# A change to a kernel

A Trainium2 kernel in raw Bass. Each change is traced through the code before it is run; then its result is given, and at the end why.

## The inputs

From the reference program:

~~~python
D_MODEL = 1024
BATCH = 1
SEQ = 512
DEPTH = 1
DEC_BATCH = 8
DEC_SEQ = 8
PAST_LEN = 4096
PAGE_SIZE = 128
EPS = 1e-6
D_FF = ((8 * D_MODEL // 3 + 127) // 128) * 128
GLA_WIDTH = D_MODEL // 2
GLA_HEADS = 4
GLA_DV = GLA_WIDTH // GLA_HEADS
GLA_DK = GLA_DV // 2
GLA_QK_WIDTH = GLA_HEADS * GLA_DK
GLA_GATE_RANK = 16
GLA_TAU = 16.0
GLA_CHUNK = 16
S5_WIDTH = D_MODEL - GLA_WIDTH
S5_P = 16
S5_GROUPS = S5_WIDTH // S5_P
S5_N = 64
S5_DT_MIN = 0.001
S5_DT_MAX = 0.1
MIX_WIDTH = GLA_WIDTH + S5_WIDTH
CROSS_HEADS = 4
CROSS_DH = D_MODEL // CROSS_HEADS
MEM_LEN = 256
IN_SIZES = (GLA_QK_WIDTH, GLA_QK_WIDTH, GLA_WIDTH, GLA_GATE_RANK, GLA_WIDTH, S5_WIDTH)
IN_WIDTH = sum(IN_SIZES)
SPLIT_POINTS = tuple(int(s) for s in np.cumsum(IN_SIZES)[:-1])
kernel_name = "hymba_gla_s5_macaron_decode_step"
~~~

The reference program's inputs, by name, type and shape:

~~~text
x_prompt: float32 [1, 512, 1024]
x_sample: float32 [8, 8, 1024]
state_gla: float32 [1, 8, 4, 64, 128]
state_s5_re: float32 [1, 8, 32, 64]
state_s5_im: float32 [1, 8, 32, 64]
cache_mem_k: float32 [1, 8, 256, 4, 256]
cache_mem_v: float32 [1, 8, 256, 4, 256]
mem_prompt: float32 [1, 256, 1024]
g_ffn1: float32 [1, 1024]
w_ffn1_gu: float32 [1, 1024, 5632]
w_ffn1_down: float32 [1, 2816, 1024]
g_mix: float32 [1, 1024]
w_in: float32 [1, 1024, 2064]
w_gla_gate: float32 [1, 16, 256]
b_gla_gate: float32 [1, 256]
g_gla_out: float32 [1, 128]
s5_lambda_re: float32 [1, 32, 64]
s5_lambda_im: float32 [1, 32, 64]
s5_log_dt: float32 [1, 32]
s5_b_re: float32 [1, 32, 64, 16]
s5_b_im: float32 [1, 32, 64, 16]
s5_c_re: float32 [1, 32, 16, 64]
s5_c_im: float32 [1, 32, 16, 64]
s5_d: float32 [1, 32, 16]
s5_w_glu: float32 [1, 32, 16, 16]
s5_b_glu: float32 [1, 32, 16]
w_out: float32 [1, 1024, 1024]
g_cross: float32 [1, 1024]
g_mem: float32 [1, 1024]
w_cq: float32 [1, 1024, 1024]
w_ckv: float32 [1, 1024, 2048]
w_co: float32 [1, 1024, 1024]
g_ffn2: float32 [1, 1024]
w_ffn2_gu: float32 [1, 1024, 5632]
w_ffn2_down: float32 [1, 2816, 1024]
g_final: float32 [1024]
~~~

## The kernel

This version passes the check below. Parts that the changes do not touch are left out, as marked.

~~~python
import math
from contextlib import ExitStack
import concourse.bass as bass
from concourse import mybir
F32 = mybir.dt.float32
F32R = mybir.dt.float32r
I32 = mybir.dt.int32
ALU = mybir.AluOpType
ACT = mybir.ActivationFunctionType
AX = mybir.AxisListType.X
P = 128
D = 1024
KD = D // P
TP, NB, BT = 512, 8, 8
TS = NB * BT
T = TP + TS
TH = T // 2
NT = (T + P - 1) // P
F = 2816
FT = F // P
FGROUPS = (8, 8, 6)
# ... lines 22 to 32 left out
CD = 256
# ... lines 34 to 42 left out
def hymba_kernel(nc, A, O, consts):
    with ExitStack() as ctx:
# ... lines 45 to 50 left out
        def S(name):
            if name not in sems:
                sems[name] = ctx.enter_context(nc.semaphore(name))
            return sems[name]
# ... lines 55 to 61 left out
        eps = sb("eps", [P, 1])
# ... lines 63 to 65 left out
        xh = sb("xh", [P, KD, T], F32R)
        xl = sb("xl", [P, KD, T], F32R)
# ... lines 68 to 75 left out
        R = sb("R", [P, T])
        gua = sb("gua", [P, 3, T])
        gs, us, act = (gua[:, i, :] for i in range(3))
# ... lines 79 to 82 left out
        MM = AR[:, 16 * T:16 * T + MW]
# ... lines 84 to 94 left out
        def bank(b, *dims, at=0, rows=P):
            n = 1
            for d in dims:
                n *= d
            v = PS[0:rows, :, :].rearrange("p b n -> p (b n)")[:, b * 512 + at:b * 512 + at + n]
            if len(dims) == 1:
                return v
            names = "abcd"[:len(dims)]
            return v.rearrange(f"p ({' '.join(names)}) -> p {' '.join(names)}",
                               **{k: d for k, d in zip(names[1:], dims[1:])})
# ... lines 105 to 167 left out
        VT = view(MM, 2048, 2, D)
# ... lines 169 to 171 left out
        mnat = view(MM, 2048, 2, D)
        msq = view(MM, 0, D)
# ... lines 174 to 176 left out
        KB = [view(Hs, 2048 * i, 2, D) for i in range(4)]
        KB += [view(Xs, 4096, 2, D), view(Xs, 6144, 2, D), KB[0], KB[1]]
        VB = [KB[2], KB[3], KB[4], KB[5], view(MM, 0, 2, D), view(MM, 2048, 2, D), view(AR, 2048, 2, D), KB[4]]
# ... lines 180 to 184 left out
        attd = view(Xs, 1552, 16)
        ppd = view(Xs, 8192, 2, M)
        qz = view(MM, 8192, KD, NB, 4 * BT)
        PTz = view(AR, 0, 2, H, NB, 4 * BT)
# ... lines 189 to 195 stand in the diff
        kept = [view(acc, 0, 2, TH), view(cst, C_SCAN + 15 * G, 2, TH)]
        sum3 = view(MM, 10240, HK, P)
        sums124 = bank(4, 3, HK * P)
        e1, e2, e4, e5 = (sq[:, i // 2, i % 2 * TH:i % 2 * TH + TH] for i in range(4))
        A11, A12, S1, S2, S4, A22, S3 = range(7)
        def operand(v, j, low):
            if j >= A22:
                return (xl if low else xh)[:, 0:HK, TH + P * (j - A22):TH + P * (j - A22 + 1)]
            return view(ARr, 16 * T + 1024 * (5 * (v % 2) + j) + 512 * low, HK, P)
        def operands(v, j, n, low):
# ... lines 206 to 212 stand in the diff
        xdiag = sq[:, 0, :]
        xin = view(MM, 0, NT, D)
        row_means, roots, row_tmp = mst[:, 6:6 + NT], mst[:, 12:12 + NT], mst[:, 18:18 + NT]
        groups = []
# ... lines 217 to 223 left out
        def ffn(which):
            f0 = 0
            for i, nf in enumerate(FGROUPS):
                add("gu", A[f"w_ffn{which}_gu"], 2 * nf, KD, 0, (f0 * P, F + f0 * P, P), f0=f0 + (which - 1) * FT,
                    seven=2 * PLAIN.get((which, i), 0))
                add("down", A[f"w_ffn{which}_down"], KD, nf, f0 * P, (0, P, 2 * P),
# ... lines 230 to 232 left out
        add("proj", A["w_in"], 8, KD, 0, [D + RANK + (4 + i) * P for i in range(4)] + [i * P for i in range(4)])
        add("proj", A["w_in"], 8, KD, 0, [(4 + i) * P for i in range(4)] + [D + RANK + i * P for i in range(4)])
        add("kv", A["w_ckv"], 16, KD, 0, (0, P, 2 * P))
        add("down", A["w_out"], KD, KD, 0, (0, P, 2 * P), norm=2, half=False)
        add("q", A["w_cq"], KD, KD, 0, (0, P, 2 * P))
        add("down", A["w_co"], KD, KD, 0, (0, P, 2 * P), norm=3, half=False)
        ffn(2)
        W_IN, KV, W_OUT, W_Q, W_O, FFN2 = 6, 8, 9, 10, 11, 12
        blocks = [(g, i) for g in groups for i in range(g["n"])]
        sevens = {n for n, (g, i) in enumerate(blocks) if i >= g.get("seven", g["n"])}
        units = [n for n in sorted(sevens) if blocks[n][1] % 2 == 0]
        seven_groups = [g for g in groups if g["kind"] == "gu" and g["seven"] < g["n"]]
        FIRST_UNIT = [0]
# ... lines 246 to 252 stand in the diff
            return min(x for x in FIRST_UNIT if x > v) - 1
        def after(v):
            return v + 1 if v + 1 not in FIRST_UNIT else None
# ... lines 256 to 264 left out
        s_x = S("s_x")
# ... lines 266 to 269 left out
        mm_done = S("mm_done")
# ... lines 271 to 274 left out
        ss, rt, r_ready = S("ss"), S("rt"), S("r_ready")
# ... lines 276 to 297 left out
        def _(e):
            def load_x(k):
                e.dma_start(xin[:, 0:4, k * P:(k + 2) * P],
                            A["x_prompt"][0, :, k * P:(k + 2) * P].rearrange("(n p) d -> p n d", p=P)).then_inc(kb_in[k // 2], 16)
            def parameters(i):
                with nc.allow_non_contiguous_dma(reason="16-column rows of w_in, small parameters"):
                    if i == 1:
                        for a in range(2):
                            e.dma_start(nat2[0:G, 0, a * 64:(a + 1) * 64], A["s5_lambda_re"][0]).then_inc(S("d_s5"), 16)
                            e.dma_start(nat2[0:G, 1, a * 64:(a + 1) * 64], A["s5_lambda_im"][0]).then_inc(S("d_s5"), 16)
                        e.dma_start(sm[:, 0, :], A["s5_log_dt"].broadcast_to([P, G])).then_inc(S("d_s5"), 16)
                    if 2 <= i <= 3:
# ... lines 310 to 313 left out
                        e.dma_start(nat[:, :, 64 * a:64 * a + 64],
                                    A[("s5_c_re", "s5_c_im")[a]][0].rearrange("(j g) p n -> (g p) j n", j=4)).then_inc(S("d_s5"), 16)
                    if i == 4:
                        e.dma_start(dd, A["s5_d"][0].rearrange("g p -> p g")).then_inc(S("d_s5"), 16)
# ... lines 318 to 321 left out
                    if i == 5:
                        e.dma_start(wzg, A["w_in"][0, :, D:D + RANK].rearrange("(k p) r -> p k r", p=P)).then_inc(S("wzg_in"), 16)
                        e.wait_ge(s_const, 6)
                        for c in range(4):
                            e.dma_start(wgate[GATE_ROWS[c]:GATE_ROWS[c] + RANK, :], A["w_gla_gate"][0]).then_inc(S("d_gla"), 16)
                        e.dma_start(bgate, A["b_gla_gate"][0].rearrange("(f p) -> p f", p=P)).then_inc(S("d_gla"), 16)
                        e.dma_start(ggla, A["g_gla_out"][0].rearrange("(p a) -> p a", a=1)).then_inc(S("d_gla"), 16)
                        e.dma_start(bglu, A["s5_b_glu"][0].rearrange("(j g) p -> (g p) j", j=4)).then_inc(S("glu_in"), 16)
# ... lines 330 to 348 left out
            e.dma_start(gnat[0:KD, :], A["g_ffn1"][0].rearrange("(k p) -> k p", p=P)).then_inc(S("g_first"), 16)
# ... lines 350 to 355 left out
            def load_masks():
                e.dma_start(cst[:, C_MASK:C_BATCH], consts[:, C_MASK:C_BATCH]).then_inc(S("cst_in"), 16)
                for a in (0, TS):
                    e.dma_start(cst[a:a + TS, C_BATCH:C_END], consts[0:TS, C_BATCH:C_END]).then_inc(S("cst_in"), 16)
# ... lines 360 to 364 left out
            for n in range(4, groups[W_O]["n0"] + 4):
# ... lines 366 to 369 left out
                if n - groups[W_Q]["n0"] in (2, 4, 6, 8):
                    e.wait_ge(mm_done, seq(groups[W_Q]["n0"]) + 2)
# ... lines 372 to 374 left out
                if n == groups[3]["n0"] + 3:
                    e.wait_ge(S("pr_done"), 7 * FIRST_FFN2)
# ... lines 377 to 384 left out
                if n == groups[KV]["n0"] + 5:
                    e.wait_ge(mm_done, seq(groups[KV]["n0"]) + 2)
                    for f in range(2):
                        e.dma_start(S0[:, f, :, :], A["state_gla"][0, :, 2 * f:2 * f + 2].rearrange("b q d e -> (q d) b e")).then_inc(S("s0_in"), 16)
# ... lines 389 to 398 left out
            for n in range(4, 2 * NB):
                if n == 4:
                    e.wait_ge(mm_done, seq(groups[W_O]["n0"]) + 2)
# ... lines 402 to 415 left out
            for m, j in enumerate(LEAVE):
                e.wait_ge(S("yo_d"), m + 1)
                e.wait_ge(S("yo_a"), m + 1)
                if j < 4:
                    e.dma_start(O["y_p"][0, j * P:(j + 1) * P, :], yo[:, j, :]).then_inc(y_out, 16)
                else:
                    e.dma_start(O["y_s"].rearrange("b t d -> (b t) d"), yo[0:TS, 4, :]).then_inc(y_out, 16)
            e.wait_ge(y_out, 16 * NT)
        @block.gpsimd
        def _(e):
            e.memset(mean_d[:], 1.0 / D).then_inc(s_const, 1)
            e.memset(eps[:], EPS).then_inc(s_const, 1)
# ... lines 428 to 430 left out
            def sums(m):
                if m > 1:
                    e.wait_ge(acc_ready, 8 * (m - 1))
                e.wait_ge(ss, m)
# ... lines 435 to 442 left out
            TTT, TSC = e.tensor_tensor, e.tensor_scalar
# ... lines 444 to 578 left out
            e.wait_ge(S("pr_done"), 7 * FIRST_FFN2)
# ... lines 580 to 584 left out
            e.wait_ge(mm_done, seq(groups[W_IN]["n0"]) + 2)
# ... lines 586 to 604 left out
            e.wait_ge(mm_done, seq(groups[W_Q]["n0"]) + 2)
# ... lines 606 to 618 left out
        def _(e):
# ... lines 620 to 622 left out
            def dense(n, par, K, xa, xb, width=TH, parts=2, ready=None, inside=None, each=None, ahead=False):
                e.wait_ge(w_lo, seq(n) + 3)
                if not ahead:
                    e.wait_ge(ps_free, seq(n) + 1)
                b0 = 6 if ahead else 2 * par
                last = None
                for i in range(K):
                    k = i
                    if ready:
                        e.wait_ge(ready[0], ready[1] + i + 1)
                    for wi, (w, x) in enumerate(((wh, xa), (wh, xb), (wl, xa))):
                        for j in range(parts):
                            last = mm(bank(b0 + j, width), w[:, par, k * P:(k + 1) * P],
                                      x[:, k, j * width:(j + 1) * width],
                                      start=(i == 0 and wi == 0), stop=(i == K - 1 and wi == 2))
                    if inside and i == inside[1]:
                        inside[0]()
                    if each:
                        each(i)
                last.then_inc(mm_done, 1)
            def dense_group(gi, xa, xb, ready=None, in_first=None, **kw):
                g = groups[gi]
                first = 0
                if ready or in_first:
                    first = 2
                    dense(g["n0"], 0, g["K"], xa, xb, ready=ready, inside=in_first and (in_first, KD - 3), **kw)
                    dense(g["n0"] + 1, 1, g["K"], xa, xb, **kw)
                for i in range(first, g["n"]):
                    dense(g["n0"] + i, i % 2, g["K"], xa, xb, **kw)
# ... lines 652 to 654 left out
            def rms(m):
                if m == 1:
                    e.wait_ge(S("win_a"), 4)
                    e.wait_ge(S("s5_v"), 4)
                e.wait_ge(acc_ready, 8 * m)
                mean_squares(acc, mean_d, 4).then_inc(ss, 1)
            def spread_roots():
                for j in range(NT):
                    w = min(P, T - j * P)
                    e.wait_ge(S("xdiag_ok"), j + 1)
                    last = mm(bank(4, w, at=j * P), mean_d[0:w, :], xdiag[0:w, j * P:j * P + w])
                last.then_inc(ss, 1)
            e.wait_ge(S("mem_in"), 16)
# ... lines 668 to 676 stand in the diff
                    w = min(P, T - j * P)
                    last = e.transpose(bank(2 + 2 * (k % 3), w, at=j * P), xin[0:w, j, k * P:(k + 1) * P],
                                       ident[0:w, 0:w])
                last.then_inc(S("x_tr"), 1)
# ... lines 681 to 717 left out
            def product(v, j, b, x_h, x_l, begins=True):
                for k in range(HK):
                    for wi, (low, x) in enumerate(((0, x_h), (0, x_l), (1, x_h))):
                        last = mm(bank(b, TH), operand(v, j, low)[:, k, :], x[:, k, :], start=begins and k == 0 and wi == 0,
                                  stop=k == HK - 1 and wi == 2, skip_group_check=True)
                last.then_inc(S("pr_done"), 1)
            def unit(v):
                n, first, U = units[v], v in FIRST_UNIT, u_bank(v)
                lo, hi, lo_t, hi_t = slice(0, HK), slice(HK, KD), slice(0, TH), slice(TH, T)
                base = HK if v >= FIRST_FFN2 else 0
                e.wait_ge(S("lo_a"), 2 * v + 1)
                if v == 0:
                    e.wait_ge(S("prep_in"), 4)
                if first:
                    e.wait_ge(ps_free, seq(n) + 1)
# ... lines 733 to 738 stand in the diff
                if v:
# ... lines 740 to 746 stand in the diff
                e.wait_ge(S("e_ok"), 4 * v + 2)
                product(v, S4, 2, xh[:, hi, hi_t], xl[:, hi, hi_t], begins=False)
                e.wait_ge(S("lo_a"), 2 * v + 2)
                product(v, A22, 3, tok_h[:, :, 3, :], tok_l[:, :, 3, :])
                e.wait_ge(S("e_ok"), 4 * v + 3)
                e.wait_ge(S("lo_s"), 2 * v + 2)
                product(v, S3, U, tok_h[:, :, 1, :], tok_l[:, :, 1, :], begins=False)
            def seven_group(i, within=None, each=None):
                for v in range(FIRST_UNIT[i], FIRST_UNIT[i + 1]):
                    unit(v)
                gi = groups.index(seven_groups[i]) + 1
                for b in range(KD):
                    if b == 0:
                        e.wait_ge(S("c_ok"), 2 * v + 1)
                    elif b == 1:
                        e.wait_ge(S("e_ok"), 4 * v + 4)
                    dense(groups[gi]["n0"] + b, b % 2, groups[gi]["K"], yh, yl, ready=(hid_lo, groups[gi - 1]["f0"]) if b == 0 else None,
# ... lines 764 to 766 left out
            dense(0, 0, KD, xh, xl, ready=(x_lo, 0), each=turn_next)
# ... lines 768 to 1051 left out
            def memory_values(n, i):
# ... lines 1053 to 1066 left out
                last.then_inc(mm_done, 1)
# ... lines 1068 to 1076 left out
            def mix_part(b, i0, i1):
# ... lines 1078 to 1090 left out
                if i1 == KD:
                    last.then_inc(mm_done, 1)
# ... lines 1093 to 1230 left out
            def turn_out(j, k0, k1):
                w = min(P, T - j * P)
                for k in range(k0, k1):
                    e.wait_ge(S("yy_ok") if k < KD - 1 else S("yy_v"), k + 1 if k < KD - 1 else 1)
                    last = e.transpose(bank(YB[j], P, at=k * P, rows=w), yy[:, k, j * P:j * P + w], ident)
                return last
            def turn_last(i):
                if i == 0:
                    e.wait_ge(ss, 4)
                    e.wait_ge(r_ready, 4)
                turn_out(4, i, i + 1)
                turn_out(1, i, i + 1)
                if i == 2:
                    e.wait_ge(ps_free, seq(len(blocks)) + 1)
                if i >= 2:
# ... lines 1246 to 1253 stand in the diff
            e.wait_ge(acc_ready, 8 * 3 + KD - 1)
            for j in range(NT):
                mm(bank(1, 1, at=j), acc[:, j * P:(j + 1) * P], mean_d[:, 0:1], start=j == 0, stop=False, skip_group_check=True)
            for j in (4, 1):
                turn_out(j, KD - 2, KD - 1)
            e.wait_ge(ps_free, seq(len(blocks)) + 2)
            turn_out(3, 0, 2)
            e.wait_ge(sq_ready, 8 * 3 + KD)
            for j in range(NT):
                w = min(P, T - j * P)
                last = mm(bank(1, 1, at=j, rows=w), sq[:, 1, j * P:j * P + w], mean_d[:, 0:1], start=False, stop=True, skip_group_check=True)
# ... lines 1265 to 1275 stand in the diff
            mark = Mark(e)
            def conv(n):
                if n >= len(blocks) or n in sevens:
                    return
                K = blocks[n][0]["K"]
                e.wait_ge(raw_in[n % 4], 16 * (n // 4 + 1))
                e.wait_ge(mm_done, seq(n) + 1)
                e.activation(wh[:, n % 2, 0:K * P], raw[:, n % 4, 0:K * P], ACT.Copy).then_inc(w_hi, 1)
            def group(gi, body, hook=None):
                g = groups[gi]
                for i in range(g["n"]):
# ... lines 1287 to 1289 left out
                    if n != 1:
                        conv(n + 2)
                    if n == 0:
                        hook()
                        conv(3)
                    body(i // 2, n, i % 2)
            def norm_in(m, i, par):
# ... lines 1297 to 1301 left out
                if m < 4:
                    e.activation(chunk(xh, k), chunk(h, k), ACT.Copy,
                                 scale=gains[:, gain_of[m], bass.ds(k, 1)]).then_inc(x_hi, 1)
                e.activation(sq[:, par, :], chunk(h, k), ACT.Square).then_inc(sq_ready, 1)
                if m == 4 and k < KD - 1:
# ... lines 1307 to 1314 stand in the diff
                if v >= 2:
                    e.wait_ge(S("pr_done"), 7 * v - 11)
                e.activation(operands(v, A11, 2, 0), raw[:, units[v] % 4, :].rearrange("p (s x) -> p s x", s=2),
                             ACT.Copy).then_inc(S("hi_ok"), 1)
            def high_sums(v):
                e.wait_ge(S("sum_ok"), 4 * v + (3 if v in SECOND else 4))
                if v >= 2:
                    e.wait_ge(S("pr_done"), 7 * v - 9)
                e.activation(operands(v, S1, 3, 0), sums124, ACT.Copy).then_inc(S("hi_ok"), 1)
            def high_last(v):
                n = units[v] + 1
                e.wait_ge(S("sum_ok"), 4 * v + (4 if v in SECOND else 3))
                if v:
                    e.wait_ge(S("pr_done"), 7 * v)
                if v in (0, FIRST_FFN2):
                    e.wait_ge(mm_done, seq(n) + 2)
                e.activation(operand(v, S3, 0), sum3, ACT.Copy).then_inc(S("hi_ok"), 1)
                e.wait_ge(raw_in[n % 4], 16 * (n // 4 + 1))
                e.activation(operand(v, A22, 0), raw[:, n % 4, 512:1024].rearrange("p (k n) -> p k n", k=HK),
                             ACT.Copy).then_inc(S("hi_ok"), 1)
            def gained(k, which):
                e.activation(xg[:, k, :], h[:, k, :], ACT.Copy, scale=gains[:, which, k:k + 1]).then_inc(S("xg_ok"), 1)
            def tokens_high(k, base=0):
                kk = k % HK
                if k < HK:
                    e.wait_ge(S("t_sum"), base + kk + 1)
                    e.activation(tok_h[:, kk, 0, :], tok_f[:, kk, 0, :], ACT.Copy).then_inc(S("t_hi"), 1)
                else:
                    e.wait_ge(S("t_sum"), base + HK + 3 * kk + 3)
                    e.activation(tok_h[:, kk, 1:4, :], tok_f[:, kk, 1:4, :], ACT.Copy).then_inc(S("t_hi"), 1)
            def keep(v, done, out, b, **kw):
                e.wait_ge(S("pr_done"), 7 * v + done)
                e.activation(out, bank(b, TH), ACT.Copy, **kw).then_inc(S("e_ok"), 1)
            def unit(v):
                high_last(v)
                if v:
                    e.wait_ge(S("c_ok"), 2 * v - 1)
                keep(v, 1, e1, u_bank(v))
# ... lines 1353 to 1359 stand in the diff
                    hidden_high(v - 1)
                keep(v, 6, e4, 3)
                e.wait_ge(g_scaled, before(v) + 1)
                e.wait_ge(hid, before(v))
                e.activation(act[:], gs[:], ACT.Silu).then_inc(g_act, 1)
            def hidden_high(v):
                e.wait_ge(hid, before(v) + 1)
                e.activation(yh[:, tile_of(v), :], us[:], ACT.Copy).then_inc(hid_hi, 1)
            def hidden(i, n, par, g):
                if par == 0:
                    e.wait_ge(g_scaled, i + (g["f0"] + 1))
                    e.activation(act[:], gs[:], ACT.Silu).then_inc(g_act, 1)
                else:
                    e.wait_ge(hid, i + (g["f0"] + 1))
                    e.activation(chunk(yh, i), us[:], ACT.Copy).then_inc(hid_hi, 1)
            def second_half_high():
                e.wait_ge(S("kept_ok"), 2)
                for i in range(2):
                    e.activation(xh[:, 2 * i:2 * i + 2, TH:T], kept[i], ACT.Copy).then_inc(S("kept_ok"), 1)
            def seven_group(i):
                for v in range(FIRST_UNIT[i], FIRST_UNIT[i + 1]):
# ... lines 1381 to 1383 left out
                for b in range(KD):
                    n = g["n0"] + b
                    if b < KD - 2 or i in (1, 4):
                        conv(n + 2)
                    if i in (0, 2, 3):
                        if b == KD - 3:
                            high_gate(v + 1)
                        elif b == KD - 2:
                            high_sums(v + 1)
                    if i == 1 and b == 2:
                        second_half_high()
                    if i == 4:
                        if b == KD - 1:
                            mark(e.activation(mst[:, 5:6], eps[:], ACT.Sqrt), "act_own")
                        e.wait_ge(ps_free, seq(n) + 3)
                        norm_in(4, b // 2, b % 2)
            def row_squares(j):
                w = min(P, T - j * P)
                mark(e.activation(xsq[0:w, :], xin[0:w, j, :], ACT.Square, accum_out=mst[0:w, j:j + 1]), "xsq_ok")
            def first_norm(m):
                if m:
                    rms(m)
                    return
                for j in (3, 4):
# ... lines 1408 to 1414 stand in the diff
                if i == 0:
                    continue
                g = A[name] if name == "g_final" else A[name][0]
                e.dma_start(gnat[KD * i:KD * i + KD, :], g.rearrange("(k p) -> k p", p=P)).then_inc(s_load, 16)
            e.wait_ge(S("prep_in"), 1)
            for k in range(KD):
                xt = bank(2 + 2 * (k % 3), T)
                e.wait_ge(S("x_tr"), k + 1)
                e.activation(xh[:, k, :], xt, ACT.Copy, scale=gains[:, G_FFN1, k:k + 1]).then_inc(x_hi, 1)
                if k % 2 == 0:
                    e.activation(h[:, k, :], xt, ACT.Copy).then_inc(x_ev[0], 1)
                if k == 0:
                    conv(0)
                if k == 6:
# ... lines 1429 to 1434 stand in the diff
                row_squares(j)
            conv(2)
            first_norm(0)
            conv(3)
            for k in range(HK):
                gained(k, G_FFN1)
            e.wait_ge(S("xg_ok"), HK)
            for i in range(2):
                e.activation(kept[i], xg[:, 2 * i:2 * i + 2, TH:T], ACT.Copy).then_inc(S("kept_ok"), 1)
            hidden(0, 0, 0, groups[0])
            for k in range(HK):
                tokens_high(k)
            hidden(0, 1, 1, groups[0])
            conv(4)
            tokens_high(4)
            hidden(1, 2, 0, groups[0])
            conv(5)
            tokens_high(5)
            hidden(1, 3, 1, groups[0])
            conv(6)
# ... lines 1455 to 1463 left out
            e.wait_ge(S("t_lo"), HK)
# ... lines 1465 to 1492 left out
            def beside(b):
# ... lines 1494 to 1508 left out
                elif b == 8:
                    with nc.allow_non_contiguous_dma(reason="16 columns a row"):
                        e.wait_ge(S("tt_zero"), 2)
                        for gi in range(8):
                            e.dma_start(wglu[16 * gi:16 * gi + 16, :, 16 * gi:16 * gi + 16],
                                        A["s5_w_glu"][0].rearrange("(j g) p q -> g p j q", j=4)[gi]).then_inc(S("glu_in"), 16)
                    swap(0)
                    swap(1)
                elif b == 9:
                    e.wait_ge(S("pe_points"), POINT["z_mm"])
                    for i in range(2):
                        mark(e.activation(zb[:, i, :].rearrange("p (a t) -> p a t", a=2), PS[:, 4 + 2 * i:6 + 2 * i, 0:TH], ACT.Identity,
                                          bias=bgate[:, i:i + 1]), "z_sb")
# ... lines 1522 to 1528 left out
                elif b == 12:
                    e.wait_ge(S("y_mm"), 8)
                    e.dma_start(mnat, A["mem_prompt"][0].rearrange("(j p) d -> p j d", p=P)).then_inc(S("mem_in"), 16)
# ... lines 1532 to 1541 left out
                    e.activation(mst[:, 2:4], mst[:, 0:2], ACT.Sqrt, bias=eps[:], scale=1.0 / D).then_inc(S("mrt"), 1)
                elif b == 13:
# ... lines 1544 to 1547 left out
                    for f in range(4):
# ... lines 1549 to 1551 left out
                        e.activation(sig[f % 2].rearrange("p (a t) -> p a t", a=2), PS[:, 4 + 2 * (f % 2):6 + 2 * (f % 2), 0:TH], ACT.Sigmoid,
                                     bias=bglu[:, f:f + 1]).then_inc(S("sig_ok"), 1)
# ... lines 1554 to 1556 left out
                elif b == 14:
                    for q in range(KD):
                        e.wait_ge(S("memt_mm"), q + 1)
                        e.activation(mh[:, q, :], bank(4 + q % 4, M), ACT.Copy, scale=gains[:, G_MEM, q:q + 1]).then_inc(S("memx_hi"), 1)
                        if q == 3:
                            e.wait_ge(S("mix_ok"), 4)
                            e.activation(zb, zt, ACT.Exp, scale=1.0 / TAU).then_inc(S("a_ok"), 1)
# ... lines 1564 to 1573 left out
            def gated(i):
# ... lines 1575 to 1591 left out
                elif i == 12:
                    e.wait_ge(S("dve_points"), POINT["oms_ok"])
                    e.activation(oroot, oms, ACT.Sqrt, bias=eps[:]).then_inc(S("ort"), 1)
# ... lines 1595 to 1601 left out
            for i in range(16):
                if i == 7:
                    e.wait_ge(mm_done, seq(n0 + i) + 3)
# ... lines 1605 to 1610 left out
                elif i % 4 == 3:
# ... lines 1612 to 1615 left out
                    e.wait_ge(mm_done, seq(n0 + i) + 3)
# ... lines 1617 to 1619 left out
                else:
                    conv(n0 + i + 2)
                    e.wait_ge(mm_done, seq(n0 + i) + 3)
# ... lines 1623 to 1639 left out
            def keep_memory(i, n, par):
                if n == groups[W_Q]["n0"]:
                    for j in range(2):
                        e.activation(KVN[:, j, D:2 * D], VT[:, j, :], ACT.Copy).then_inc(S("v_nat"), 1)
                if n == groups[W_Q]["n0"] + 3:
                    e.wait_ge(S("nat_ok"), 4)
                    e.wait_ge(S("v_nat"), 2)
                    for j in range(2):
                        for a, nm in enumerate(("mem_k", "mem_v")):
                            e.dma_start(O[nm][0, 0, j * P:(j + 1) * P].rearrange("m h d -> m (h d)"),
                                        KVN[:, j, a * D:(a + 1) * D]).then_inc(kv_out, 16)
            group(W_Q, keep_memory, hook=lambda: rms(2))
            def softmax(r):
# ... lines 1653 to 1655 left out
                for hd in range(H):
                    e.activation(pp[:, hd, :], bank(0, H, M)[:, hd, :], ACT.Exp, bias=att[:, 4 + hd:5 + hd],
                                 scale=CD ** -0.5, accum_out=att[:, 8 + hd:9 + hd]).then_inc(S("exp_ok"), 1)
            def softmax_decode(c):
                e.wait_ge(S("mx_ok"), ROWS["decode"][c])
                e.activation(ppd[:, c, :], bank(7, M, at=c * M), ACT.Exp, bias=attd[:, 4 + c:5 + c],
                             scale=CD ** -0.5, accum_out=attd[:, 8 + c:9 + c]).then_inc(S("exp_ok"), 1)
# ... lines 1663 to 1702 left out
            for k in range(KD):
                conv(n0 + k + 2)
                if k:
                    tokens_high(k - 1, base=4 * HK)
                e.wait_ge(ps_free, seq(n0 + k) + 3)
                norm_in(3, k // 2, k % 2)
# ... lines 1709 to 1725 stand in the diff
                seven_group(i)
            e.wait_ge(ss, 5)
            e.activation(yst[:, 0, :], bank(1, NT), ACT.Sqrt, bias=eps[:]).then_inc(rt, 1)
            e.wait_ge(S("yst_ok"), 1)
            for m, j in enumerate(LEAVE):
                w = min(P, T - j * P)
                e.wait_ge(S("y_tr"), m + 1)
                e.activation(yo[0:w, j, D // 2:D], bank(YB[j] + 1, D // 2, rows=w), ACT.Copy, scale=yst[0:w, 0, j:j + 1]).then_inc(S("yo_a"), 1)
# ... lines 1734 to 1736 left out
        def _(e):
            mark = Mark(e)
            TTT, TSC, STT, CP = e.tensor_tensor, e.tensor_scalar, e.scalar_tensor_tensor, e.tensor_copy
# ... lines 1740 to 1744 left out
            def conv(n):
                if n >= len(blocks) or n in sevens:
                    return
                K = blocks[n][0]["K"]
                e.wait_ge(w_hi, seq(n) + 1)
                TTT(wl[:, n % 2, 0:K * P], raw[:, n % 4, 0:K * P], wh[:, n % 2, 0:K * P].bitcast(F32), ALU.subtract).then_inc(w_lo, 1)
            def group(gi, body, hook=None, after=None):
                g = groups[gi]
                for i in range(g["n"]):
# ... lines 1754 to 1760 left out
                    e.wait_ge(mm_done, seq(n) + 3)
# ... lines 1762 to 1772 left out
            def norm_in(m, i, par):
                k = i * 2 + par
                if m < 4:
                    e.wait_ge(x_hi, i * 2 + (8 * m + par + 1))
                    STT(chunk(xl, k), chunk(h, k), gains[:, gain_of[m], bass.ds(k, 1)], chunk(xh, k).bitcast(F32),
                        ALU.mult, ALU.subtract).then_inc(x_lo, 1)
            def inverse(root, square, tmp, name):
                own(e.reciprocal(root, root))
                newton(root, square, tmp, name)
            def newton(root, square, tmp, name):
                own(STT(tmp, root, -0.5, root, ALU.mult, ALU.mult))
                own(STT(tmp, square, EPS, tmp, ALU.add, ALU.mult))
                mark(STT(root, tmp, 1.5, root, ALU.add, ALU.mult), name)
            def rms(m):
                if m == 0:
                    e.wait_ge(S("xsq_ok"), NT)
                    own(TSC(row_means, mst[:, 0:NT], 1.0 / D, None, ALU.mult))
                    e.wait_ge(rt, 1)
                    inverse(roots, row_means, row_tmp, "dve_own")
                    for j in range(NT):
                        w = min(P, T - j * P)
                        TSC(xdiag[0:w, j * P:j * P + w], ident[0:w, 0:w], roots[0:w, j:j + 1], float(D), ALU.mult, ALU.mult).then_inc(S("xdiag_ok"), 1)
# ... lines 1795 to 1802 stand in the diff
                    hk = chunk(h, k)
                    STT(two(hk), halves(2 * par), 0.5 if g["half"] else 1.0, two(hk), ALU.mult, ALU.add).then_inc(ps_free, 1)
                return body
# ... lines 1806 to 1814 left out
            def sum_of(j, v):
                g, u = units[v], units[v] + 1
                if j == S1:
                    e.wait_ge(raw_in[g % 4], 16 * (g // 4 + 1))
                    e.wait_ge(raw_in[u % 4], 16 * (u // 4 + 1))
                    if v:
                        e.wait_ge(S("lo_s"), 2 * v - 1)
                    ins = TTT(bank(4, 512), raw_half(u, 0), raw_half(u, 1), ALU.add)
                elif j == S2:
                    e.wait_ge(S("sum_ok"), 4 * v + 1)
                    ins = TTT(bank(5, 512), bank(4, 512), raw_half(g, 0), ALU.add)
                elif j == S3:
                    if v:
                        e.wait_ge(S("lo_s"), 2 * v)
                    ins = TTT(view(MM, 10240, 512), raw_half(g, 0), raw_half(u, 0), ALU.add)
                else:
                    e.wait_ge(S("sum_ok"), 4 * v + 2)
                    ins = TTT(bank(6, 512), bank(5, 512), raw_half(g, 1), ALU.add)
                ins.then_inc(S("sum_ok"), 1)
            def low_sums(v):
                e.wait_ge(S("hi_ok"), 4 * v + 2)
                TTT(operands(v, S1, 3, 1), sums124, operands(v, S1, 3, 0).bitcast(F32), ALU.subtract).then_inc(S("lo_s"), 1)
            def low_last(v):
                e.wait_ge(S("hi_ok"), 4 * v + 3)
                TTT(operand(v, S3, 1), sum3, operand(v, S3, 0).bitcast(F32), ALU.subtract).then_inc(S("lo_s"), 1)
            def tokens_low(k, base=0):
                kk = k % HK
                e.wait_ge(S("t_hi"), base + k + 1)
                if k < HK:
                    TTT(tok_l[:, kk, 0, :], tok_f[:, kk, 0, :], tok_hf[:, kk, 0, :], ALU.subtract).then_inc(S("t1_lo"), 1)
                else:
                    TTT(tok_l[:, kk, 1:4, :], tok_f[:, kk, 1:4, :], tok_hf[:, kk, 1:4, :], ALU.subtract).then_inc(S("t_lo"), 1)
            def token_sums(k, which=G_FFN1):
# ... lines 1848 to 1850 left out
                if k < HK:
                    e.wait_ge(S("xg_ok"), k + (1 if which == G_FFN1 else HK + 1))
# ... lines 1853 to 1858 left out
            def finish(v):
                e.wait_ge(S("pr_done"), 7 * v + 7)
                e.wait_ge(S("e_ok"), 4 * v + 4)
                TTT(two(us[:]), two(sq[:, 1, :]), bank(u_bank(v), TH)[:, None, :].broadcast_to([P, 2, TH]), ALU.subtract).then_inc(S("c_ok"), 1)
                e.wait_ge(S("c_ok"), 2 * v + 2)
                own(TTT(us[:], us[:], R[:], ALU.mult))
                e.wait_ge(g_act, before(v) + 1)
                TTT(us[:], us[:], act[:], ALU.mult).then_inc(hid, 1)
            def hidden_low(v):
# ... lines 1868 to 1870 left out
                TTT(yl[:, f, :], us[:], yh[:, f, :].bitcast(F32), ALU.subtract).then_inc(hid_lo, 1)
            def unit(v):
# ... lines 1873 to 1895 left out
                TTT(two(gs[:]), two(sq[:, 0, :]), halves(1), ALU.add).then_inc(S("c_ok"), 1)
                e.wait_ge(S("c_ok"), 2 * v + 1)
                TTT(gs[:], gs[:], R[:], ALU.mult).then_inc(g_scaled, 1)
            def hidden(i, n, par, g):
                if par == 0:
                    TTT(two(gs[:]), halves(6 if n == 2 else 0), two(R[:]), ALU.mult).then_inc(g_scaled, 1)
                    e.wait_ge(g_scaled, i + (g["f0"] + 1))
                    e.sem_inc(ps_free, 1)
                else:
                    TTT(two(us[:]), halves(2), two(R[:]), ALU.mult).then_inc(ps_free, 1)
                    e.wait_ge(ps_free, seq(n) + 3)
                    e.wait_ge(g_act, i + (g["f0"] + 1))
                    TTT(us[:], us[:], act[:], ALU.mult).then_inc(hid, 1)
            def second_half_low():
                e.wait_ge(S("kept_ok"), 4)
                for i in range(2):
                    TTT(xl[:, 2 * i:2 * i + 2, TH:T], kept[i], xh[:, 2 * i:2 * i + 2, TH:T].bitcast(F32), ALU.subtract).then_inc(S("kept_ok"), 1)
            def plain_low(i, n, par, g):
                if par:
                    e.wait_ge(hid, i + (g["f0"] + 1))
                    e.wait_ge(hid_hi, i + (g["f0"] + 1))
                    TTT(chunk(yl, i), us[:], chunk(yh, i).bitcast(F32), ALU.subtract).then_inc(hid_lo, 1)
            def seven_group(i, within=None):
# ... lines 1919 to 1923 left out
                for b in range(KD):
                    n = g["n0"] + b
                    e.wait_ge(mm_done, seq(n) + 3)
# ... lines 1927 to 1994 left out
            e.sem_inc(mm_done, 2)
# ... lines 1996 to 1998 left out
            for k in range(KD):
# ... lines 2000 to 2005 left out
                if k % 2:
                    CP(h[:, k, :], xt).then_inc(x_ev[1], 1)
# ... lines 2008 to 2013 left out
            for n in range(8):
                if n == 7:
                    low_sums(0)
                e.wait_ge(mm_done, seq(n) + 3)
# ... lines 2018 to 2051 left out
            def proj(f0, scales):
                def body(i, n, par):
                    f = i * 2 + (f0 + par)
                    TTT(two(chunk(PR, f)), halves(2 * par), two(R[:]), ALU.mult).then_inc(ps_free, 1)
# ... lines 2056 to 2080 left out
            def beside(b):
# ... lines 2082 to 2085 left out
                elif b == 4:
                    e.wait_ge(S("tt_in"), 16 * L5)
                    for s in range(1, L5, 2):
                        e.wait_ge(S("ut_mm"), s + 1)
                        CP(UT[:, :, s, :], bank(4 + s % 4, G, P5, rows=C5)).then_inc(S("ut_v"), 1)
# ... lines 2091 to 2172 left out
            for b in range(16):
# ... lines 2174 to 2177 left out
                e.wait_ge(mm_done, seq(n) + 3)
                TTT(two(PR[:, b, :]), halves(2 * (b % 2)), two(R[:]), ALU.mult).then_inc(ps_free, 1)
# ... lines 2180 to 2211 left out
            def gated_outputs(hh):
                if hh == 0:
                    e.wait_ge(S("rs_ok"), H)
                    e.wait_ge(S("ot_mm"), 1)
                    STT(og[:, :, TP:T], bank(2, H, TS), ggla[:, 0:1], PR[:, 12:16, TP:T], ALU.mult, ALU.mult).then_inc(S("og_ok"), 1)
# ... lines 2217 to 2261 left out
            for i in range(KD):
                n = n0 + i
                e.wait_ge(mm_done, seq(n) + 3)
# ... lines 2265 to 2272 left out
            def proj(f0):
                def body(i, n, par):
                    f = i * 2 + (f0 + par)
                    TTT(two(chunk(PR, f)), halves(2 * par), two(R[:]), ALU.mult).then_inc(ps_free, 1)
# ... lines 2277 to 2311 left out
            def keep_keys(b):
                if b >= 2:
                    e.wait_ge(S("ssm_mm"), b - 1)
                for hd in (1, 3):
                    q = 4 * b + hd
                    e.wait_ge(S("kbt_mm"), q + 1)
                    CP(KBT[b % 2][hd].rearrange("p f m -> p (f m)"), bank(4 + q % 3, 512)).then_inc(S("kbt_v"), 1)
# ... lines 2319 to 2368 left out
            for k in range(KD):
                n = n0 + k
                e.wait_ge(mm_done, seq(n) + 3)
                STT(two(h[:, k, :]), halves(2 * (k % 2)), 1.0, two(h[:, k, :]), ALU.mult, ALU.add).then_inc(ps_free, 1)
                conv(n + 2)
                if k:
# ... lines 2375 to 2398 stand in the diff
            inverse(yst[:, 0, :], bank(1, NT), yst[:, 1, :], "yst_ok")
            for m, j in enumerate(LEAVE):
                w = min(P, T - j * P)
                e.wait_ge(S("y_tr"), m + 1)
                mark(TSC(yo[0:w, j, 0:D // 2], bank(YB[j], D // 2, rows=w), yst[0:w, 0, j:j + 1], None, ALU.mult), "yo_d")
_INS = ["x_prompt", "x_sample", "state_gla", "state_s5_re", "state_s5_im", "cache_mem_k", "cache_mem_v", "mem_prompt",
# ... lines 2405 to 2407 left out
_OUTS = [("y_p", (1, TP, D)), ("y_s", (NB, BT, D)), ("gla_p", (1, 1, H, DK, DV)), ("s5_re_p", (1, 1, G, N5)),
# ... lines 2409 to 2422 left out
def kernel(**inputs):
# ... lines 2424 to 2428 left out
    arrays, A, O = {}, {}, {}
    for name in _INS:
        a = _np.ascontiguousarray(inputs[name])
        arrays[f"in_{name}"] = a
        A[name] = nc.dram_tensor(f"in_{name}", a.shape, _mybir.dt.from_np(a.dtype), kind="ExternalInput").ap()
# ... lines 2434 to 2436 left out
    for name, shape in _OUTS:
        O[name] = nc.dram_tensor(f"out_{name}", shape, _mybir.dt.float32, kind="ExternalOutput").ap()
# ... lines 2439 to 2441 left out
~~~

## The check

Each version is built for the chip and then run in the instruction-level simulator with its race detector on. The run must end, and the outputs must be finite and agree with the reference within bounds. A version can fail by a data race, a semaphore race, a deadlock, NaN or inf, wrong values, a read of memory that it has not written, or a refusal by the build. The simulator fills memory that was never written with NaN and refuses most reads of bytes that still belong to an earlier tile.

## Change 1, to the kernel above

~~~diff
--- before.py
+++ after.py
@@ -189,7 +189,7 @@
         ROWS = dict(prompt=(1, 2, 4, 5), decode=(3, 6))
         EXPS = dict(prompt=(4, 8, 13, 17), decode=(9, 18))
         TURNS = dict(prompt=(1, 2, 3, 5), decode=(4, 6))
-        HK, PLAIN = KD // 2, {(1, 0): 4, (2, 0): 2, (1, 2): FGROUPS[2]}
+        HK, PLAIN = KD // 2, {(1, 0): 4, (2, 0): 1, (1, 2): FGROUPS[2]}
         xg = view(MM, 7168, HK, T)
         tok_h, tok_l = view(ARr, 0, HK, 4, TH), view(ARr, 8 * T, HK, 4, TH)
         tok_hf, tok_f = tok_h.bitcast(F32), view(AR, 8 * T, HK, 4, TH)
@@ -206,7 +206,7 @@
             return view(ARr, 16 * T + 1024 * (5 * (v % 2) + j), n, 1024)[:, :, 512 * low:512 * low + 512]
         yy = PR[:, 0:8, :]
         YB = (4, 6, 0, 2, 4)
-        LEAVE = (1, 3, 4, 2, 0)
+        LEAVE = (1, 3, 2, 4, 0)
         yo = view(MM, 0, NT, D)
         yst = view(MM, NT * D, 3, NT)
         xsq = gua.rearrange("p i t -> p (i t)")[:, 0:D]
@@ -246,7 +246,7 @@
         for g in seven_groups:
             FIRST_UNIT.append(FIRST_UNIT[-1] + (g["n"] - g["seven"]) // 2)
         FIRST_FFN2 = FIRST_UNIT[2]
-        SECOND = (1, FIRST_FFN2 + 1)
+        SECOND = (1, FIRST_FFN2, FIRST_FFN2 + 1)
         def seq(n):
             return sum(1 for m in range(n) if m not in sevens)
         def last_unit(v):
@@ -668,9 +668,11 @@
             e.wait_ge(s_const, 5)
             e.wait_ge(S("g_first"), 16)
             e.transpose(bank(1, KD), gnat[0:KD, :], ident[0:KD, 0:KD]).then_inc(S("lam_mm"), 1)
-            e.wait_ge(s_x, 16)
+            e.wait_ge(S("s_x01"), 16)
             def turn_x(k):
                 e.wait_ge(kb_in[k // 2], 16)
+                if k == 2:
+                    e.wait_ge(s_x, 16)
                 if k >= 3:
                     e.wait_ge(x_ev[(k - 3) % 2], (k - 3) // 2 + 1)
                 for j in range(NT):
@@ -733,6 +735,10 @@
                 if v >= 2:
                     e.wait_ge(S("c_ok"), 2 * v - 2)
                 product(v, A11, U, xh[:, lo, lo_t], xl[:, lo, lo_t])
+                if first:
+                    if v:
+                        e.wait_ge(S("c_ok"), 2 * v - 1)
+                    product(v, A12, 1, xh[:, hi, lo_t], xl[:, hi, lo_t])
                 e.wait_ge(S("lo_s"), 2 * v + 1)
                 if first:
                     e.wait_ge(ps_free, seq(n) + 2)
@@ -740,7 +746,8 @@
                     e.wait_ge(S("c_ok"), 2 * v - 1)
                 e.wait_ge(S("t1_lo"), base + HK)
                 product(v, S1, 2, tok_h[:, :, 0, :], tok_l[:, :, 0, :])
-                product(v, A12, 1, xh[:, hi, lo_t], xl[:, hi, lo_t])
+                if not first:
+                    product(v, A12, 1, xh[:, hi, lo_t], xl[:, hi, lo_t])
                 e.wait_ge(S("t_lo"), base + HK)
                 e.wait_ge(S("e_ok"), 4 * v + 1)
                 product(v, S2, U, tok_h[:, :, 2, :], tok_l[:, :, 2, :], begins=False)
@@ -1246,8 +1253,7 @@
                     turn_out(2, i - 2, i - 1)
             n0 = groups[FFN2]["n0"]
             dense(n0, 0, KD, xh, xl, ready=(x_lo, 24), inside=(lambda: rms(3), KD - 3))
-            for b in range(1, 4):
-                dense(n0 + b, b % 2, KD, xh, xl)
+            dense(n0 + 1, 1, KD, xh, xl)
             seven_group(2)
             seven_group(3)
             seven_group(4, each=turn_last)
@@ -1265,11 +1271,11 @@
             last.then_inc(ss, 1)
             turn_out(1, KD - 1, KD).then_inc(S("y_tr"), 1)
             turn_out(3, 2, KD).then_inc(S("y_tr"), 1)
-            turn_out(4, KD - 1, KD).then_inc(S("y_tr"), 1)
+            turn_out(4, KD - 1, KD)
             e.wait_ge(S("yst_ok"), 1)
-            turn_out(2, KD // 2, KD).then_inc(S("y_tr"), 1)
-            e.wait_ge(S("yo_d"), 3)
-            e.wait_ge(S("yo_a"), 3)
+            turn_out(2, KD // 2, KD).then_inc(S("y_tr"), 2)
+            e.wait_ge(S("yo_d"), 4)
+            e.wait_ge(S("yo_a"), 4)
             turn_out(0, 0, KD).then_inc(S("y_tr"), 1)
         @block.scalar
         def _(e):
@@ -1307,8 +1313,11 @@
                     e.activation(chunk(yy, k), chunk(h, k), ACT.Copy,
                                  scale=gains[:, G_FINAL, bass.ds(k, 1)]).then_inc(S("yy_ok"), 1)
             def rms(m):
-                e.wait_ge(ss, m + 1)
-                mark(e.activation(R[:], bank(4, T), ACT.Ln, bias=eps[:]), "act_own")
+                if m == 3:
+                    e.wait_ge(S("mean_ok"), 1)
+                else:
+                    e.wait_ge(ss, m + 1)
+                mark(e.activation(R[:], us[:] if m == 3 else bank(4, T), ACT.Ln, bias=eps[:]), "act_own")
                 e.activation(R[:], R[:], ACT.Exp, scale=-0.5).then_inc(rt, 1)
             def high_gate(v):
                 e.wait_ge(raw_in[units[v] % 4], 16 * (units[v] // 4 + 1))
@@ -1353,7 +1362,7 @@
                 high_gate(after(v)) if after(v) else conv(units[v] + 2)
                 if v:
                     e.wait_ge(S("c_ok"), 2 * v)
-                keep(v, 2, e5, 2, scale=-1.0)
+                keep(v, 3 if v in FIRST_UNIT else 2, e5, 2, scale=-1.0)
                 high_sums(after(v)) if after(v) else conv(units[v] + 3)
                 keep(v, 4, e2, u_bank(v))
                 if v not in FIRST_UNIT:
@@ -1408,7 +1417,8 @@
                     row_squares(j)
                 e.activation(roots, mst[:, 0:NT], ACT.Sqrt, bias=eps[:], scale=1.0 / D).then_inc(rt, 1)
             e.dma_start(ident, consts[:, C_ID:C_ID + P]).then_inc(S("mem_in"), 16)
-            e.dma_start(xin[0:TS, 4, :], A["x_sample"].rearrange("b t d -> (b t) d")).then_inc(s_x, 16)
+            e.dma_start(xin[0:TS, 4, 0:2 * P], A["x_sample"].rearrange("b t d -> (b t) d")[:, 0:2 * P]).then_inc(S("s_x01"), 16)
+            e.dma_start(xin[0:TS, 4, 2 * P:D], A["x_sample"].rearrange("b t d -> (b t) d")[:, 2 * P:D]).then_inc(s_x, 16)
             e.wait_ge(s_const, 5)
             mark(e.activation(mst[:, 5:6], eps[:], ACT.Copy), "act_own")
             for i, name in enumerate(("g_ffn1", "g_mix", "g_cross", "g_ffn2", "g_final", "g_mem")):
@@ -1429,6 +1439,7 @@
                     conv(1)
             for i in range(4):
                 e.wait_ge(kb_in[i], 16)
+            e.wait_ge(S("s_x01"), 16)
             e.wait_ge(s_x, 16)
             mark(e.activation(mst[:, 5:6], eps[:], ACT.Sqrt), "act_own")
             for j in range(3):
@@ -1709,17 +1720,12 @@
                 if k < HK:
                     gained(k, G_FFN2)
             n0 = groups[FFN2]["n0"]
-            for b in range(4):
-                i = b // 2
-                if b == 0:
-                    rms(3)
-                    tokens_high(KD - 1, base=4 * HK)
-                conv(n0 + b + 2)
-                if b == 2:
-                    high_gate(FIRST_FFN2)
-                elif b == 3:
-                    high_sums(FIRST_FFN2)
-                hidden(i, n0 + b, b % 2, groups[FFN2])
+            high_gate(FIRST_FFN2)
+            rms(3)
+            tokens_high(KD - 1, base=4 * HK)
+            high_sums(FIRST_FFN2)
+            for b in range(2):
+                hidden(0, n0 + b, b, groups[FFN2])
             e.wait_ge(S("t_lo"), 2 * HK)
             e.wait_ge(acc_ready, 24)
             for i in range(2, 5):
@@ -1795,8 +1801,11 @@
                     e.wait_ge(ss, 1)
                     mark(CP(R[:], bank(4, T)), "r_ready")
                     return
+                if m == 3:
+                    for j in (S1, S2, S4):
+                        sum_of(j, FIRST_FFN2)
                 e.wait_ge(rt, m + 1)
-                newton(R[:], bank(4, T), gs[:], "r_ready")
+                newton(R[:], us[:] if m == 3 else bank(4, T), gs[:], "r_ready")
             def down(g):
                 def body(i, n, par):
                     k = i * 2 + par
@@ -2375,24 +2384,22 @@
                     tokens_low(k - 1, base=KD)
                 e.wait_ge(ps_free, seq(n) + 3)
                 norm_in(3, k // 2, k % 2)
+                if k == KD - 1:
+                    e.wait_ge(ss, 4)
+                    CP(us[:], bank(4, T)).then_inc(S("mean_ok"), 1)
+                    e.wait_ge(S("mean_ok"), 1)
                 token_sums(k, G_FFN2)
             n0 = groups[FFN2]["n0"]
-            for b in range(4):
-                n, i, g = n0 + b, b // 2, groups[FFN2]
+            g = groups[FFN2]
+            rms(3)
+            for b in range(2):
+                e.wait_ge(mm_done, seq(n0 + b) + 3)
+                hidden(0, n0 + b, b, g)
                 if b == 0:
-                    rms(3)
-                    conv(n + 2)
-                    tokens_low(KD - 1, base=KD)
-                if b == 3:
                     low_sums(FIRST_FFN2)
-                e.wait_ge(mm_done, seq(n) + 3)
-                hidden(i, n, b % 2, g)
-                if b:
-                    conv(n + 2)
-                plain_low(i, n, b % 2, g)
-                if b == 2:
-                    for j in (S1, S2, S3, S4):
-                        sum_of(j, FIRST_FFN2)
+                    sum_of(S3, FIRST_FFN2)
+            tokens_low(KD - 1, base=KD)
+            plain_low(0, n0 + 1, 1, g)
             for i in range(2, 5):
                 seven_group(i)
             e.wait_ge(rt, 5)
~~~

### Trace

**Step 1. Hunks in order.**
- `PLAIN[(2, 0)]` goes from 2 to 1, so FFN2's first gate/up group has 2 dense blocks and 14 product blocks.
- `LEAVE` swaps tiles 4 and 2.
- `SECOND` gains `FIRST_FFN2`, which sets the `sum_ok` thresholds.
- Tensor start-up and the scalar DMA: `x_sample` is split over `s_x01` and `s_x`.
- Tensor `unit`: A12 (bank 1) precedes S1 (bank 2) for first units.
- Tensor FFN2: two dense blocks instead of four.
- Tensor tail: `y_tr` rises by 2 on tile 2, and tile 0 waits for 4.
- Scalar `rms(3)`: reads `us` behind `mean_ok`, not bank 4.
- Scalar `keep` for e5: threshold 3 for first units.
- Scalar and vector FFN2 starts are reordered; vector copies banks 4-5 into `us` and sums into banks 4-6 early.

**Step 2. Unit numbering.** The units per group are 4, 8, 7, 8, 6, so `FIRST_UNIT` = [0, 4, 12, 19, 27, 33] and `FIRST_FFN2` stays 12. `units[12]` is block n0+2. `conv(n0+2)` and `conv(n0+3)` would return at once, since both blocks are in `sevens`. Blocks n0 and n0+1 are converted at W_O trips 6 and 7 by `conv(n + 2)`. `dense(n0)` and `dense(n0 + 1)` therefore have their weights.

**Step 3. Does the wait for `ss` 4 inside the W_O loop deadlock?** At k=7 vector runs `norm_in(3, 3, 1)`, then `e.wait_ge(ss, 4)`. Tensor raises `ss` inside `dense(n0, ...)` at i=5, after `x_lo` >= 30, which vector has already supplied (32 after k=7). `acc_ready` 24 comes from the running sums of a stage whose scalar squares are all issued in the loop. Scalar then runs `high_gate(12)`, which needs `pr_done` 73 (84 are done) and its raw block, and waits for `mean_ok`, which vector raises next. `token_sums(7)` follows, so `tokens_high(7)` can go after `rms(3)`. There is no cycle among the printed lines.

**Step 4. Banks 4 and 5.** T is 576, so the mean covers bank 4 and 64 columns of bank 5. Vector copies it to `us` and waits for its own `mean_ok` before `sum_of(S1)` writes bank 4. Scalar `Ln` and `newton` now read `us`, so nobody needs the bank afterwards. `us` is next written by `hidden` at b=1, after `newton` has waited for `rt` 4, which scalar raises after its `Ln`. The copy has one PSUM input, and each sum has at most one. All of these are legal for VectorE.

**Step 5. Is R read too soon?** `newton` ends in `mark(STT(root, ...), name)`, and with the conversions gone the next vector instruction is `TTT(two(gs[:]), halves(0), two(R[:]))`, separated only by an `mm_done` wait. The Trainium skill's VectorE page says the drain does not make a same-engine read after write safe. The definition of `Mark` is left out. Its printed uses show what it must do: `inverse(roots, ..., "dve_own")` is followed directly by `TSC(... roots ...)`, and `inverse(yst, ..., "yst_ok")` by a read of `yst` behind `y_tr` 1, which does not depend on `yst_ok`. In a passing kernel `mark` must therefore wait itself. The suspicion rests on that inference and is closed by it.

**Step 6. Sum counts for unit 12.** `rms(3)` issues S1, S2, S4: `sum_ok` 49, 50, 51. `high_sums(12)` waits for 51 because 12 is in `SECOND`. `low_sums(12)` waits for `hi_ok` 50: `high_gate` makes 49, `high_sums` 50. S3 then waits for `lo_s` 24 and makes `sum_ok` 52, which `high_last` awaits. `high_last` also waits for `mm_done` `seq(n0+3)+2`, which is both dense blocks done, before it overwrites `xh[:, 0:HK, TH:]`. The counts agree.

**Step 7. Early operand writes in MM.** `high_gate(12)` writes MM columns 0-511 and 1024-1535. The earlier users (`VB[4]`, for example) were read by tensor before W_O, and scalar has waited for the evacuation of W_O's last block. `xg` at MM 7168-9471 lies in the odd operand slot. `high_sums(13)` writes there only after scalar's `tokens_high(7)` has waited for the last token sum.

**Step 8. Product order in first units.** The order is A11, A12, S1, S2, S4, A22, S3. For v=12 `ps_free` `seq(n)+1` frees block n0's banks 0 and 1 before A12 writes bank 1, and `c_ok` 23 is awaited. S1 waits for `seq(n)+2`, which frees banks 2 and 3. `keep(v, 3, e5, 2)` now matches S1 as third product. S2 waits for `e_ok` 4v+1 and S4 for 4v+2, so bank 2 is copied before S4 adds. `high_gate` at 7(v-2)+3 still covers A11 and A12 in both orders.

**Step 9. Odd unit count and `u_bank`.** All groups formerly had an even count; now group 2 has seven. The down dense b=0 writes banks 0 and 1 after `c_ok` 2v+1 only, so the last unit's U must not be bank 0 while `finish` reads it. The body of `u_bank` is left out. A helper `last_unit(v)` exists; its use is not shown. If U counts back from the last unit, U repeats only from unit 11 to 12, with the whole mixer between. If U went by v's parity, unit 18 could collide. This stays open.

**Step 10. Rest of the FFN2 start.** Scalar `hidden(0, n0, 0)` waits for `g_scaled`, raised at vector b=0; vector b=1 waits for `g_act`; then `hid`, `hid_hi`, `plain_low`. `tokens_low(7)` waits for `t_hi` 16, already issued by scalar, before scalar's `t_lo` wait. No instruction waits on a later one. The raw loads, gpsimd's `lo_a` work and `tile_of` are left out.

**Step 11. `x_sample`.** Tiles k=0 and 1 read columns 0-255 behind `s_x01`. `turn_x(2)` waits for `s_x`, and tensor runs in order afterwards. Scalar waits for both before `row_squares`. Each DMA has its own semaphore.

**Step 12. Tail.** `y_tr` goes 1 (tile 1), 2 (tile 3), 4 (tile 2, with tile 4 earlier in tensor order), 5. Readers wait for 1, 2, 3, 4, 5 in the order 1, 3, 2, 4, 0. The PSUM page says matmuls complete in program order, so tile 4 is covered. Tile 0 shares bank 4 with tile 4, the fourth to leave, and `yo_d`/`yo_a` 4 matches. Bank 1 is overwritten only after `yst_ok`. The Trainium skill's main page speaks of compute increments by 1; an increment of 2 on a transpose is a small doubt, though `sem_inc(mm_done, 2)` already stands in the code.

**Step 13. Weighing.** No certain fault was met. The riskiest new access is `sum_of(S1, FIRST_FFN2)` writing bank 4 under the mean, closed by `e.wait_ge(S("mean_ok"), 1)`. The remaining doubts are `u_bank` with seven units, which would be a race, and the increment of 2. A pass is forecast.

Verdict before the run: it passes the check (chance of passing: 73 in 100).

### Result

The version passed the check. It also gave the right result on a Trainium2 chip.

## Why change 1 passed

A near version failed with a semaphore race:

~~~text
SemaphoreRace: PE (I-1486) waits for semaphore $106 s_x >= 16, which can be met by Activation (I-11886) (incremented it to 16) and also by Activation (I-11887) (incremented it to 32): on hardware the wait may pass after either.
~~~

From that version to this one:

~~~diff
--- before.py
+++ after.py
@@ -669,7 +669,9 @@
             e.wait_ge(S("g_first"), 16)
             e.transpose(bank(1, KD), gnat[0:KD, :], ident[0:KD, 0:KD]).then_inc(S("lam_mm"), 1)
-            e.wait_ge(s_x, 16)
+            e.wait_ge(S("s_x01"), 16)
             def turn_x(k):
                 e.wait_ge(kb_in[k // 2], 16)
+                if k == 2:
+                    e.wait_ge(s_x, 16)
                 if k >= 3:
                     e.wait_ge(x_ev[(k - 3) % 2], (k - 3) // 2 + 1)
@@ -1416,6 +1418,6 @@
                 e.activation(roots, mst[:, 0:NT], ACT.Sqrt, bias=eps[:], scale=1.0 / D).then_inc(rt, 1)
             e.dma_start(ident, consts[:, C_ID:C_ID + P]).then_inc(S("mem_in"), 16)
-            for c in (slice(0, 2 * P), slice(2 * P, D)):
-                e.dma_start(xin[0:TS, 4, c], A["x_sample"].rearrange("b t d -> (b t) d")[:, c]).then_inc(s_x, 16)
+            e.dma_start(xin[0:TS, 4, 0:2 * P], A["x_sample"].rearrange("b t d -> (b t) d")[:, 0:2 * P]).then_inc(S("s_x01"), 16)
+            e.dma_start(xin[0:TS, 4, 2 * P:D], A["x_sample"].rearrange("b t d -> (b t) d")[:, 2 * P:D]).then_inc(s_x, 16)
             e.wait_ge(s_const, 5)
             mark(e.activation(mst[:, 5:6], eps[:], ACT.Copy), "act_own")
@@ -1438,4 +1440,5 @@
             for i in range(4):
                 e.wait_ge(kb_in[i], 16)
+            e.wait_ge(S("s_x01"), 16)
             e.wait_ge(s_x, 16)
             mark(e.activation(mst[:, 5:6], eps[:], ACT.Sqrt), "act_own")
~~~

The weakest place is the `x_sample` load. It is now two DMAs into disjoint columns of `xin[0:TS, 4, :]`. The first increments `s_x01` and the second `s_x`, so a count of 16 on either has one source.

`turn_x(0)` and `turn_x(1)` read columns 0-255 behind `e.wait_ge(S("s_x01"), 16)`. `turn_x(2)` adds `e.wait_ge(s_x, 16)`, and later tiles follow it on the tensor queue. The scalar engine waits for both before its `row_squares` calls.

In the near version both DMAs did `.then_inc(s_x, 16)`. The message names the tensor engine's `s_x >= 16`, which I-11886 can meet (to 16) and so can I-11887 (to 32). That wait stood before `turn_x`, and the hunk shows no wait for 32. The rule behind the message is that a wait must not be meetable by an increment it did not count, unless that increment is ordered after the wait or after the increments the wait counted; nothing orders the second DMA's increment in either way here. The Trainium skill's DMA page agrees: with two DMAs in flight on one semaphore, early completions of one can fill the other's count, and it asks for one semaphore per in-flight slot.

The `us` copy of banks 4-5, closed by `mean_ok`, is the other delicate move; no near run tests it.

The trace in hindsight. The forecast was right. Step 11 decided the place the near run exposes: "Each DMA has its own semaphore", with `turn_x(2)` waiting for `s_x`. It did not spell out the shared-count hazard, and step 13 ranked the bank 4 overwrite as riskiest instead. The recounts hold: units 4, 8, 7, 8, 6; `pr_done` 73 against 84; `sum_ok` 49 to 52; `y_tr` 1, 2, 4, 5. Step 5 rested on an inference about the left-out `Mark`, and step 9 left `u_bank` open because its body is left out. The pass, in the simulator and on the chip, settles the seven-unit group and the `y_tr` increment of 2 for this version.

To carry over. When one DMA load is split in two so that a reader can start early, check that each part has its own semaphore, or that the later part's increment is ordered after the earlier part's or after the wait for it, and that every reader, on each engine, waits for the part it reads.
